# A change to a kernel

A Trainium2 kernel in raw Bass. Each change is traced through the code before it is run; then its result is given, and at the end why.

## The inputs

From the reference program:

~~~python
D_MODEL = 1024
BATCH = 1
SEQ = 1024
DEPTH = 1
D_MIX = 2 * D_MODEL
GLA_HEADS = 4
GLA_DV = D_MIX // 2
GLA_DK = GLA_DV // 2
GLA_HEAD_K = GLA_DK // GLA_HEADS
GLA_HEAD_V = GLA_DV // GLA_HEADS
GLA_GATE_RANK = 16
GLA_GATE_TAU = 16.0
GLA_CHUNK = 64
SSD_DINNER = D_MIX - GLA_DV
SSD_HEADDIM = 64
SSD_HEADS = SSD_DINNER // SSD_HEADDIM
SSD_GROUPS = 2
SSD_HPG = SSD_HEADS // SSD_GROUPS
SSD_STATE = 64
SSD_CONV = 4
SSD_CHUNK = 64
SSD_CONV_DIM = SSD_DINNER + 2 * SSD_GROUPS * SSD_STATE
IN_SIZES = (GLA_DK, GLA_DK, GLA_DV, GLA_DV, GLA_GATE_RANK, SSD_DINNER, SSD_CONV_DIM, SSD_HEADS)
D_IN_PROJ = GLA_DK * 2 + GLA_DV * 2 + GLA_GATE_RANK + SSD_DINNER + SSD_CONV_DIM + SSD_HEADS
MEM_LEN = 256
MEM_HEADS = 4
MEM_HEAD_DIM = D_MODEL // MEM_HEADS
PEER_HEADS = 8
PEER_N_KEYS = 128
PEER_EXPERTS = PEER_N_KEYS * PEER_N_KEYS
PEER_KEY_DIM = 128
PEER_HALF = PEER_KEY_DIM // 2
PEER_TOPK = 16
PEER_BLOCK = 64
DEEPNORM_ALPHA = (2.0 * DEPTH) ** 0.25
LN_EPS = 1e-5
~~~

The reference program's inputs, by name, type and shape:

~~~text
x: float32 [1, 1024, 1024]
mem: float32 [1, 256, 1024]
w_in: float32 [1, 1024, 5408]
gla_wg2: float32 [1, 16, 512]
gla_bg: float32 [1, 512]
gla_norm_g: float32 [1, 256]
ssd_conv_w: float32 [1, 4, 1280]
ssd_conv_b: float32 [1, 1280]
ssd_dt_bias: float32 [1, 16]
ssd_a_log: float32 [1, 16]
ssd_d: float32 [1, 16]
ssd_norm_g: float32 [1, 1024]
w_out: float32 [1, 2048, 1024]
ln1_g: float32 [1, 1024]
ln1_b: float32 [1, 1024]
ca_wq: float32 [1, 1024, 1024]
ca_wk: float32 [1, 1024, 1024]
ca_wv: float32 [1, 1024, 1024]
ca_wo: float32 [1, 1024, 1024]
ln2_g: float32 [1, 1024]
ln2_b: float32 [1, 1024]
peer_wq: float32 [1, 1024, 1024]
peer_keys: float32 [1, 2, 128, 64]
peer_u: float32 [1, 16384, 1024]
peer_v: float32 [1, 16384, 1024]
ln3_g: float32 [1, 1024]
ln3_b: float32 [1, 1024]
~~~

## The kernel

This version passes the check below. Parts that the changes do not touch are left out, as marked.

~~~python
from contextlib import ExitStack
import math
import concourse.bass as bass
from concourse import mybir
F32 = mybir.dt.float32
F32R = mybir.dt.float32r
U32 = mybir.dt.uint32
BF16 = mybir.dt.bfloat16
ALU = mybir.AluOpType
ACT = mybir.ActivationFunctionType
AX = mybir.AxisListType.X
P = 128
SEQ = 1024
D = 1024
TILES = SEQ // P
KC = D // P
MEM = 256
HEADS_CA = 4
MEM_SCALE = (D // HEADS_CA) ** -0.5
PHEADS = 8
NKEYS = 128
TOPK = 16
PICKS = PHEADS * TOPK
LAG = TOPK + 4
U_RING = 5
V_RING = 8
QUAD = 32
SIDE = 4
ALPHA = 2.0 ** 0.25
LN_EPS = 1e-5
LEAST = -3.0e38
GLA_BLOCKS = 4
# ... lines 33 to 38 stand in the diff
KINDS = 6
LEVELS = 7
RMS_EPS = 1e-6
MIX_STEPS = 3
FRONT_STEPS = 28
FIRST_STEPS = 22
BANDS = ((0, 2, 16), (2, 2, 8), (4, 4, 4), (8, 8, 2))
CELLS = sum(rows * width for _, rows, width in BANDS)
FIRST_HEADS = 3
FIRST_LATE = 39
CHUNKS = 40
GATES_CHUNK = 39
FRONT_STAGES = 58
STAGE_SLOTS = 24
CHUNK_SLOTS = 32
GATHERED = 6
DENSE = TILES - GATHERED
DT = DENSE * P
KEPT = 5
HALF_KEYS = NKEYS // 2
TOKENS = 8
GROUPS = DT // TOKENS
GROUP_TICKS = GROUPS // 2
HALF_TICKS = GROUP_TICKS + 2 * HALF_KEYS
STREAM = 3
TAIL_STEPS = 4
def allocators(nc, ctx):
    def sb(name, shape, dt):
        return ctx.enter_context(nc.sbuf_tensor(name, shape, dt))
    def psum(name, shape, dt):
        return ctx.enter_context(nc.psum_tensor(name, shape, dt))
    def sem(name):
        return ctx.enter_context(nc.semaphore(name))
    return sb, psum, sem
def project_inputs(nc, a, scanT_dram, nat_dram, scalars):
# ... lines 74 to 80 stand in the diff
        w_nat = sb("w_nat", [P, KC, 512], F32)
        w_nat_h = [sb(f"w_nat_high{i}", [P, KC, 512], F32R) for i in range(2)]
        w_nat_l = [sb(f"w_nat_low{i}", [P, KC, 512], F32R) for i in range(2)]
        wg2 = sb("wg2", [RANK, GLA_BLOCKS * P], F32)
# ... lines 85 to 94 stand in the diff
        dt_tmp = sb("dt_tmp", [P, 3, TILES * HEADS_SSD], F32)
        a_neg = sb("a_neg", [P, HEADS_SSD], F32)
        a_all = sb("a_all", [P, TILES * HEADS_SSD], F32)
        group = [psum(f"group{i}", [P, 1024], F32) for i in range(4)]
# ... lines 99 to 105 stand in the diff
        waits_passed = sem("pool1_waits_passed")
        low_ready, dt_made = sem("low_ready"), sem("dt_made")
        gate_made, gate_read = sem("gate_made"), sem("gate_read")
        tr_made, tr_read = sem("tr_made"), sem("tr_read")
        nat_made, nat_read = sem("nat_made"), sem("nat_read")
        staged = sem("staged")
        stored = [sem(f"stored{i}") for i in range(2)]
        conv_done = sem("conv_done")
        consts_made = sem("consts1_made")
        act_step, dve_step = sem("act1_step"), sem("dve1_step")
        dt_biased, dt_logged, a_ready, cs_made = sem("dt_biased"), sem("dt_logged"), sem("a_ready"), sem("cs_made")
        cs_exp_in, cs_exp_out = sem("cs_exp_in"), sem("cs_exp_out")
        gate_min, gate_log, gate_sum = sem("gate_min"), sem("gate_log"), sem("gate_sum")
        NQK = 2 * GLA_BLOCKS
        NTR = NQK + XBC_BLOCKS
        taps = small_cols[:, GLA_BLOCKS:GLA_BLOCKS + CONV * XBC_BLOCKS]
        NG, PAIRS = GLA_BLOCKS, TILES // 2
# ... lines 123 to 133 stand in the diff
                sp.dma_start(tri[:, :], a["tri"]).then_inc(given, 16)
                def next_tr(i, j):
                    sp.wait_ge(tr_split, 2 * (2 * i + j + 1))
                    sp.dma_start(w_tr[j][:, :, :], a["w_tr"][2 * i + 2 + j]).then_inc(tr_loaded[j], 16)
                def next_nat(n):
                    sp.wait_ge(nat_split, 2 * n)
                    sp.dma_start(w_nat[:, :, :], a["w_nat"][n]).then_inc(nat_loaded, 16)
                def store(dst, src_slot, count):
                    sp.wait_ge(staged, count + 1)
                    sp.dma_start(dst, stage[src_slot][:, :]).then_inc(stored[src_slot], 16)
                for j in range(2):
                    next_tr(0, j)
                for g in range(NG):
                    store(scanT_dram[g], 0, 2 * g)
                    store(scanT_dram[NTR + g], 1, 2 * g + 1)
                    next_tr(1 + g // 2, g % 2)
                sp.wait_ge(gate_sum, NG)
                sp.wait_ge(gate_made, NG)
                sp.dma_start(w_nat[:, :, :], a["w_nat"][0]).then_inc(nat_loaded, 16)
                with sp.Fori(NG // 2, NTR // 2 - 2) as i:
                    for j in range(2):
# ... lines 155 to 174 left out
            @block.gpsimd
            def _(pool):
                def split_tr(i, j):
                    first = isinstance(i, int) and i == 0
                    pool.wait_ge(tr_loaded[j], 16 * (i + 1))
                    if not first:
                        pool.wait_ge(tr_made, 2 * i + j - 1)
                    pool.sem_inc(waits_passed, 1)
                    pool.tensor_copy(w_tr_h[j][:, :, :], w_tr[j][:, :, :]).then_inc(tr_split, 1)
                    pool.wait_ge(tr_split, 2 * (2 * i + j) + 1)
                    pool.sem_inc(waits_passed, 1)
                    pool.tensor_tensor(w_tr_l[j][:, :, :], w_tr[j][:, :, :], w_tr_h[j][:, :, :].bitcast(F32),
                                       ALU.subtract).then_inc(tr_split, 1)
                def split_nat(kind, half):
                    n = 2 * kind + half
                    pool.wait_ge(nat_loaded, 16 * (n + 1))
                    if not (isinstance(kind, int) and kind == 0):
                        pool.wait_ge(nat_made, PAIRS * (n - 1))
                    pool.sem_inc(waits_passed, 1)
                    pool.tensor_copy(w_nat_h[half][:, :, :], w_nat[:, :, :]).then_inc(nat_split, 1)
                    pool.wait_ge(nat_split, 2 * n + 1)
# ... lines 196 to 203 stand in the diff
                pool.wait_ge(nat_loaded, 16)
                for b in range(NTR - 4, NTR):
                    split_tr(b // 2, b % 2)
                    ks = slice(4 * (b % 2), 4 * (b % 2) + 4)
                    if b < NTR - 2:
                        last = pool.tensor_copy(w_nat_h[0][:, ks, :], w_nat[:, ks, :])
                    else:
                        last = pool.tensor_tensor(w_nat_l[0][:, ks, :], w_nat[:, ks, :],
                                                  w_nat_h[0][:, ks, :].bitcast(F32), ALU.subtract)
                    if b % 2 == 1:
                        last.then_inc(nat_split, 1)
                    if b == NTR - 3:
                        pool.wait_ge(nat_split, 1)
                split_nat(0, 1)
                with pool.Fori(1, 3) as kind:
                    for half in range(2):
# ... lines 220 to 240 stand in the diff
                    return last
                def transposed(i, j):
                    pe.wait_ge(tr_split, 2 * (2 * i + j + 1))
                    if not (isinstance(i, int) and i == 0):
                        pe.wait_ge(tr_read, 2 * i + j - 1)
# ... lines 246 to 265 stand in the diff
                                         low[:, c * 512:(c + 1) * 512], start=True, stop=True)
                    last.then_inc(gate_made, 1)
                transposed(2, 1)
                with pe.Fori(3, NTR // 2) as i:
                    for j in range(2):
                        transposed(i, j)
                def natural(kind, half):
                    pe.wait_ge(nat_split, 2 * (2 * kind + half + 1))
                    for q in range(PAIRS):
                        count = (2 * kind + half) * PAIRS + q
                        if isinstance(count, int) and count < 2:
                            pe.wait_ge(tr_read, NTR)
                        else:
                            pe.wait_ge(nat_read, count - 1)
                        for e in range(2):
                            t = 2 * q + e
                            last = product(group[q % 2][:, e * 512:(e + 1) * 512],
                                           lambda p, k: (x_h, x_l)[p][:, k, t * P:(t + 1) * P],
                                           lambda p, k: (w_nat_h, w_nat_l)[p][half][:, k, :])
                        last.then_inc(nat_made, 1)
                for half in range(2):
                    natural(0, half)
                with pe.Fori(1, 3) as kind:
                    for half in range(2):
# ... lines 290 to 300 stand in the diff
                act.activation(dt_tmp[:, 1, :], dt_tmp[:, 1, :], ACT.Exp, scale=-1.0).then_inc(act_step, 1)
                act.wait_ge(act_step, 3)
                act.activation(dt_tmp[:, 1, :], dt_tmp[:, 1, :], ACT.Ln, bias=1.0).then_inc(dt_logged, 1)
                def gate(g):
                    act.wait_ge(gate_min, g + 1)
                    if g >= 2:
                        act.wait_ge(gate_sum, g - 1)
                    act.activation(conv[g % 2][:, :], low_ps[:, :], ACT.Abs,
                                   bias=small_cols[:, g:g + 1]).then_inc(act_step, 1)
                    act.wait_ge(act_step, 4 + 3 * g)
                    act.activation(conv[g % 2][:, :], conv[g % 2][:, :], ACT.Exp, scale=-1.0).then_inc(act_step, 1)
                    act.wait_ge(act_step, 5 + 3 * g)
                    act.activation(conv[g % 2][:, :], conv[g % 2][:, :], ACT.Ln, bias=1.0).then_inc(gate_log, 1)
                    act.wait_ge(gate_sum, g + 1)
                    if g >= 1:
                        act.wait_ge(stored[1], 16 * g)
                    act.activation(stage[1][:, :], padded[g % 2][:, CONV - 1:], ACT.Copy,
                                   scale=1.0 / GATE_TAU).then_inc(staged, 1)
                    act.wait_ge(staged, 2 * g + 2)
                    act.sem_inc(act_step, 1)
                def copy_out(i, j, scale):
                    act.wait_ge(tr_made, 2 * i + j + 1)
                    act.wait_ge(stored[j], 16 * (NG // 2 + i))
                    act.activation(stage[j][:, :], group[j][:, :], ACT.Copy, scale=scale).then_inc(staged, 1)
                    act.wait_ge(staged, NG + 2 * i + j + 1)
                    act.sem_inc(tr_read, 1)
                for g in range(NG):
# ... lines 328 to 330 left out
                    act.activation(stage[0][:, :], group[g % 2][:, :], ACT.Copy, scale=Q_SCALE).then_inc(staged, 1)
# ... lines 332 to 341 left out
                def convolved(i, j):
                    b = 2 * i + j
                    act.wait_ge(tr_made, NQK + b + 1)
                    act.activation(padded[j][:, CONV - 1:], group[j][:, :], ACT.Copy).then_inc(tr_read, 1)
                    act.wait_ge(conv_done, b + 1)
                    act.wait_ge(stored[j], 16 * ((NG + NQK) // 2 + i))
                    act.activation(stage[j][:, :], conv[j][:, :], ACT.Silu).then_inc(staged, 1)
                with act.Fori(0, XBC_BLOCKS // 2) as i:
                    for j in range(2):
                        convolved(i, j)
                def natural(kind, half, func):
                    for q in range(PAIRS):
                        count = (2 * kind + half) * PAIRS + q
                        act.wait_ge(nat_made, count + 1)
                        act.wait_ge(stored[q % 2], 16 * ((NG + NTR) // 2) + 32 * ((2 * kind + half) * (PAIRS // 2) + q // 2))
                        act.activation(stage[q % 2][:, :], group[q % 2][:, :], func).then_inc(staged, 1)
                        act.wait_ge(staged, NG + NTR + count + 1)
                        act.sem_inc(nat_read, 1)
                for half in range(2):
                    natural(0, half, ACT.Copy)
                with act.Fori(1, 3) as kind:
                    for half in range(2):
                        natural(kind, half, ACT.Silu)
            @block.vector
            def _(dve):
# ... lines 367 to 380 stand in the diff
                z3 = "p (t h) -> p t h"
                def per_head(row):
                    return row.unsqueeze(1).to_broadcast([P, TILES, HEADS_SSD])
                dve.tensor_tensor(dt_tmp[:, 0, :].rearrange(z3, h=HEADS_SSD),
                                  dt_ps[:, 0:TILES * HEADS_SSD].rearrange(z3, h=HEADS_SSD),
                                  per_head(small_rows[:, 0, :]), ALU.add).then_inc(dt_biased, 1)
                dve.memset(carry, 1.0).then_inc(dve_step, 1)
                dve.wait_ge(dve_step, 1)
                dve.memset(carry.rearrange("p (t u) -> p t u", u=P)[:, :, 0:1], 0.0).then_inc(consts_made, 1)
                dve.wait_ge(consts_made, 4)
                dve.wait_ge(dt_logged, 1)
                dve.wait_ge(dt_biased, 1)
                dve.scalar_tensor_tensor(dt_tmp[:, 2, :], dt_tmp[:, 0, :], 0.0, dt_tmp[:, 1, :], ALU.max,
                                         ALU.add).then_inc(dve_step, 1)
                dve.wait_ge(dve_step, 2)
                dt3 = dt_tmp[:, 2, :].rearrange(z3, h=HEADS_SSD)
                dve.tensor_copy(scalars[:, :, 1, :], dt3)
                dve.wait_ge(act_step, 1)
                dve.scalar_tensor_tensor(a_all[:, :].rearrange(z3, h=HEADS_SSD), dt3, -1.0,
                                         per_head(a_neg[:, :]), ALU.mult, ALU.mult).then_inc(a_ready, 1)
                dve.wait_ge(a_ready, 1)
                dve.tensor_copy(scalars[:, :, 0, :], a_all[:, :].rearrange(z3, h=HEADS_SSD))
                dve.wait_ge(cs_made, 1)
                cs = dt_ps[:, 512:512 + P].rearrange(z3, h=HEADS_SSD)
                total = dt_ps[:, 512 + P:512 + 2 * P].rearrange(z3, h=HEADS_SSD)
# ... lines 406 to 409 left out
                dve.tensor_tensor(scalars[:, :, 4, :], scalars[:, :, 5, :], cs, ALU.subtract).then_inc(cs_exp_in, 1)
                for g in range(NG):
# ... lines 412 to 415 left out
                    dve.tensor_scalar(t, low_ps[:, :], small_cols[:, g:g + 1], 0.0, ALU.add, ALU.min).then_inc(gate_min, 1)
                    dve.wait_ge(gate_min, g + 1)
                    dve.wait_ge(gate_log, g + 1)
                    dve.tensor_tensor(t, t, conv[g % 2][:, :], ALU.subtract).then_inc(gate_read, 1)
                    dve.wait_ge(gate_read, g + 1)
                    dve.tensor_tensor_scan(t, carry, t, 0.0, ALU.mult, ALU.add).then_inc(gate_sum, 1)
                dve.wait_ge(cs_exp_out, 1)
                dve.tensor_tensor(scalars[:, :, 4, :], scalars[:, :, 4, :], scalars[:, :, 1, :],
                                  ALU.mult)
                dve.wait_ge(staged, 2 * NG)
                for b in range(XBC_BLOCKS):
                    j = b % 2
                    dve.wait_ge(tr_read, NQK + b + 1)
                    if b >= 2:
                        dve.wait_ge(staged, NG + NQK + b - 1)
                    dve.tensor_scalar(conv[j][:, :], padded[j][:, 0:SEQ], taps[:, CONV * b:CONV * b + 1],
                                      small_cols[:, GLA_BLOCKS + CONV * XBC_BLOCKS + b:GLA_BLOCKS + CONV * XBC_BLOCKS + b + 1],
                                      ALU.mult, ALU.add).then_inc(dve_step, 1)
                    for tap in range(1, CONV):
                        dve.wait_ge(dve_step, 3 + 3 * b + tap)
                        last = dve.scalar_tensor_tensor(conv[j][:, :], padded[j][:, tap:tap + SEQ],
                                                        taps[:, CONV * b + tap:CONV * b + tap + 1],
                                                        conv[j][:, :], ALU.mult, ALU.add)
                        last.then_inc(dve_step if tap < CONV - 1 else conv_done, 1)
        with nc.Block() as block:
            @block.sync
            def _(sp):
# ... lines 443 to 449 stand in the diff
        sb, psum, sem = allocators(nc, ctx)
        w_out = sb("w_out", [P, 2 * KC, D], F32)
        ident = sb("ident2", [P, P], F32)
        tri = sb("tri2", [P, P], F32)
        ident16 = sb("ident16", [P, P], BF16)
        future16 = sb("future16", [P, P], BF16)
        level_mask = sb("level_mask", [P, LEVELS + 1, P], BF16)
        gainT = sb("gainT", [P, 2 * KC], F32)
        d_row = sb("d_row", [P, HEADS_SSD], F32)
        ln = sb("ln_rows1", [P, 2, D], F32)
        eps = sb("eps2", [P, 2], F32)
        qkb = sb("qkb", [P, 3, GLA_BLOCKS * P], F32)
        xsb = sb("xsb", [P, KC + 1, P], F32)
        cT = sb("cT", [P, 2, P], F32)
        v_in = sb("v_in", [P, D], F32)
        gate_in = sb("gate_in", [P, 2, D], F32)
        x_in = sb("x_in", [P, D], F32)
        expo = sb("expo", [P, LEVELS, GLA_BLOCKS * P], F32)
        q_lv = sb("q_lv", [P, LEVELS, GLA_BLOCKS * P], F32)
        k_lv = sb("k_lv", [P, LEVELS, GLA_BLOCKS * P], F32)
# ... lines 470 to 479 left out
        scal = sb("scal", [P, 2, KINDS, HEADS_SSD], F32)
# ... lines 481 to 483 left out
        decay = sb("decay", [P, HEADS_SSD, P], F32)
# ... lines 485 to 500 left out
        qkb_loaded, xsb_loaded, v_loaded, gate_loaded, x_loaded = (
# ... lines 502 to 522 left out
        def first(t):
            return isinstance(t, int) and t == 0
        def final(t):
            return isinstance(t, int) and t == TILES - 1
        with nc.Block() as block:
            @block.sync
            def _(sp):
# ... lines 530 to 546 left out
                def load_x(t):
                    sp.dma_start(x_in[:, :], a["x"][t]).then_inc(x_loaded, 16)
# ... lines 549 to 552 left out
                for dst, name in ((ident[:, :], "ident"), (tri[:, :], "tri"), (ident16[:, :], "ident16"), (future16[:, :], "future16"),
# ... lines 554 to 587 left out
            def _(pe):
                pe.wait_ge(consts, CONSTS)
                pe.wait_ge(zeros_made, 4)
                def turned(t, part):
                    src, ready = (o_sb, og_ready) if part == "OTa" else (y_sb, yg_ready)
                    pe.wait_ge(ready, t + 1)
                    for k in range(KC):
                        last = pe.transpose(place[part][:, k * P:(k + 1) * P], src[:, k * P:(k + 1) * P],
                                            ident[:, :])
# ... lines 597 to 608 left out
                def decays(t, s, g):
                    part = f"CS{g}"
                    for c in range(2):
# ... lines 612 to 614 left out
                        for q in range(4):
                            h = 8 * g + 4 * c + q
                            last = pe.matmul(place[part][:, c * 512 + q * P:c * 512 + (q + 1) * P],
                                             scal[:, s, 0, h:h + 1].to_broadcast([P, P]), tri[:, :],
                                             start=False, stop=(q == 3), skip_group_check=True)
                    last.then_inc(made[part], 1)
                def levels(t, h):
                    part = f"L{h}"
                    cols = slice(h * P, (h + 1) * P)
# ... lines 624 to 628 left out
                def body(t, s):
# ... lines 630 to 632 left out
                    for k in range(KC):
                        last = pe.transpose(place["X"][:, k * P:(k + 1) * P], xsb[:, k, :], ident[:, :])
# ... lines 635 to 642 left out
                    for h in range(GLA_BLOCKS):
                        pe.transpose(place["KB"][:, h * P:(h + 1) * P], k_end[:, h * P:(h + 1) * P], ident[:, :])
                    pe.transpose(place["KB"][:, 512:512 + P], xsb[:, KC, :], ident[:, :]).then_inc(made["KB"], 1)
# ... lines 646 to 651 left out
                    for g in range(2):
                        rows = slice(64 * g, 64 * g + 64)
# ... lines 654 to 674 left out
                    for h in range(GLA_BLOCKS):
                        e = slice(h * 256, (h + 1) * 256)
# ... lines 677 to 682 left out
                    for h in range(GLA_BLOCKS):
                        e = slice(h * 256, (h + 1) * 256)
# ... lines 685 to 689 left out
                    for c in range(2):
                        pe.matmul(place["YD"][:, c * 512:(c + 1) * 512], ident[:, :], skip[:, c * 512:(c + 1) * 512],
# ... lines 692 to 703 left out
                    for g in range(2):
                        rows = slice(64 * g, 64 * g + 64)
# ... lines 706 to 724 left out
            def _(act):
# ... lines 726 to 733 left out
                def body(t, s):
# ... lines 735 to 737 left out
                    act.activation(xs[:, :], place["X"][:, :], ACT.Copy).then_inc(read["X"], 1)
# ... lines 739 to 741 left out
                    act.activation(kb_nat[:, :], place["KB"][:, 0:5 * P], ACT.Copy).then_inc(read["KB"], 1)
# ... lines 743 to 752 left out
                    for h in range(GLA_BLOCKS):
                        e = slice(h * 256, (h + 1) * 256)
# ... lines 755 to 760 left out
                    for g in range(2):
                        e = slice(g * 512, (g + 1) * 512)
# ... lines 763 to 777 left out
                def turned_scaled(t, part):
                    j = KC if part == "OTb" else 0
                    act.wait_ge(made[part], t)
                    for k in range(KC):
                        last = act.activation(mixT[:, j + k, :], place[part][:, k * P:(k + 1) * P],
                                              ACT.Copy, scale=gainT[:, j + k:j + k + 1])
# ... lines 784 to 795 left out
            def _(dve):
# ... lines 797 to 803 left out
                def exponents(t):
                    dve.wait_ge(qkb_loaded, 48 * (t + 1))
                    for lv in range(LEVELS):
# ... lines 807 to 809 left out
                        dve.tensor_tensor(e[:, :, 0, :], ref, b[:, :, 0, :], ALU.subtract)
                        dve.tensor_tensor(e[:, :, 1, :], b[:, :, 1, :], ref, ALU.subtract)
                    b = qkb[:, 2, :].rearrange("p (h u) -> p h u", u=P)
                    dve.tensor_tensor(exp_end[:, :].rearrange("p (h u) -> p h u", u=P),
                                      b[:, :, P - 1:P].to_broadcast([P, GLA_BLOCKS, P]), b,
                                      ALU.subtract).then_inc(expo_in, 1)
# ... lines 816 to 827 left out
                def norm_first(t):
                    dve.wait_ge(made["OUT"], t)
                    dve.wait_ge(x_loaded, 16 * t)
# ... lines 831 to 839 left out
                def norm_second(t):
# ... lines 841 to 844 left out
                    dve.tensor_scalar(x_in[:, :], x_in[:, :], moments[:, 0:1], lstd[:, 1:2], ALU.subtract,
# ... lines 846 to 850 left out
                def body(t, s):
# ... lines 852 to 858 left out
                    def each(kind, width, rows=slice(0, P), hs=slice(0, HEADS_SSD)):
# ... lines 860 to 878 left out
                    dve.tensor_tensor(heads(skip[:, :], 64), heads(xs[:, :], 64),
                                      d_row[:, :].unsqueeze(2).to_broadcast([P, HEADS_SSD, 64]),
# ... lines 881 to 892 left out
                    for h in range(GLA_BLOCKS):
                        e = slice(h * 256, (h + 1) * 256)
# ... lines 895 to 900 left out
                    for h in range(GLA_BLOCKS):
                        e = slice(h * 256, (h + 1) * 256)
# ... lines 903 to 919 left out
                    sides = [slice(64 * g, 64 * g + 64) for g in range(2)]
                    for g, rows in enumerate(sides):
                        last = dve.tensor_tensor(heads(hstate[rows, :], 64), heads(hstate[rows, :], 64),
                                                 each(5, 64, rows, slice(8 * g, 8 * g + 8)), ALU.mult)
# ... lines 924 to 932 left out
                    for g in range(2):
                        e = slice(g * 512, (g + 1) * 512)
# ... lines 935 to 946 left out
def retrieval_constants(sb, sem):
    return dict(pwq=sb("pwq", [P, KC, D], F32), keys=sb("keys", [P, NKEYS], F32), ident=sb("ident3", [P, P], F32),
                iota=sb("iota3", [P, NKEYS + TOPK], F32), ln=sb("ln_rows3", [P, 4, D], F32), h1=sb("h1_tile", [P, D], F32),
                consts_loaded=sem("consts3_loaded"), pwq_loaded=sem("pwq_loaded"), h1_loaded=sem("h1_loaded"))
def build_memory_tables(nc, a, h1_dram, tables, kept):
    with ExitStack() as ctx:
        sb, psum, sem = allocators(nc, ctx)
# ... lines 954 to 971 left out
        with nc.Block() as block:
            @block.sync
            def _(sp):
                sp.dma_start(mem_sb[:, :, :], a["memT"]).then_inc(piece_loaded[0][0], 16)
                for i, name in enumerate(("wk", "wv")):
                    for b in range(N_PIECES):
                        cols = slice(b * D // N_PIECES, (b + 1) * D // N_PIECES)
# ... lines 979 to 983 left out
                for dst, src in ((kept["ident"][:, :], a["ident"]), (kept["iota"][:, :], a["iota"]),
# ... lines 985 to 1025 left out
            def _(act):
                for g in range(2 * N_PROJ + 2 * KC):
                    act.wait_ge(group_done, g + 1)
                    act.activation(destination(g), groups[g % 4][:, :], ACT.Copy).then_inc(group_copied, 1)
def attend_and_retrieve(nc, h1_dram, h2_dram, peer_u, peer_uT, peer_v, out, tables, kept):
    with ExitStack() as ctx:
        sb, psum, sem = allocators(nc, ctx)
        pwq, keys, ident, iota, ln, h1, consts_loaded, pwq_loaded, h1_loaded = (
            kept[k] for k in ("pwq", "keys", "ident", "iota", "ln", "h1", "consts_loaded", "pwq_loaded", "h1_loaded"))
# ... lines 1035 to 1160 left out
        with nc.Block() as block:
# ... lines 1162 to 1262 left out
            def _(pe):
# ... lines 1264 to 1280 left out
                def to_T(source):
                    for k in range(KC):
                        last = pe.transpose(small[:, k * P:(k + 1) * P], source[:, k * P:(k + 1) * P], ident[:, :])
# ... lines 1284 to 1342 left out
                def turn_dense():
                    pe.wait_ge(dense_loaded, 16)
                    pe.wait_ge(keyscores_ready, TILES)
                    for e, to in enumerate((small[:, :], wide[:, 0:D])):
                        for k in range(KC):
                            last = pe.transpose(to[:, k * P:(k + 1) * P], dense_h2[:, e, k * P:(k + 1) * P], ident[:, :])
                    last.then_inc(dense_turned, 1)
                    pe.wait_ge(picks_ready, DENSE)
                    for w, kind in enumerate((idx_v, gates_v, idx)):
                        for e in range(DENSE):
                            at = D + w * DT + e * P
                            last = pe.transpose(wide[:, at:at + P], kind[:, (GATHERED + e) % KEPT, :].bitcast(F32),
                                                ident[:, :])
# ... lines 1356 to 1427 left out
            def _(act):
# ... lines 1429 to 1439 left out
                def spread(t, s, n):
# ... lines 1441 to 1448 left out
                    act.activation(spread_w[:, g % V_RING, :], comb[:, :], ACT.Copy,
                                   scale=w_v[:, h % 2, j:j + 1]).then_inc(diag_ready, 1)
                def front(f, s, n):
                    if n == 2:
# ... lines 1453 to 1455 left out
                        act.activation(work[:, D:2 * D], small[:, :],
                                       ACT.Copy).then_inc(h1T_ready, 1)
# ... lines 1458 to 1464 left out
                    if n == 20:
                        act.wait_ge(probsT_made, f + 1)
                        act.activation(probsT, small[:, :], ACT.Copy).then_inc(probsT_ready, 1)
# ... lines 1468 to 1471 left out
                    if n == 40:
                        act.wait_ge(h2T_made, f + 1)
                        act.activation(work[:, D:2 * D], small[:, :],
                                       ACT.Copy).then_inc(h2T_ready, 1)
                    if n == 51:
                        act.wait_ge(pq_made, f + 1)
                        act.activation(work[:, 3 * D:4 * D], small[:, :],
                                       ACT.Copy).then_inc(pq_ready, 1)
                    if n == 56:
                        act.wait_ge(keyscores_made, f + 1)
                        for c in range(2):
                            last = act.activation(scores[:, c * D:(c + 1) * D], wide[:, c * D:(c + 1) * D], ACT.Copy)
# ... lines 1484 to 1488 left out
                def turned_dense():
                    act.wait_ge(dense_turned, 1)
                    for e, source in enumerate((small[:, :], wide[:, 0:D])):
                        last = act.activation(dense_hT[:, :, e * P:(e + 1) * P],
                                              source.rearrange("p (k t) -> p k t", k=KC), ACT.Copy)
                    last.then_inc(dense_ready, 1)
                    act.wait_ge(picks_turned, 1)
                    act.activation(picksT, wide[:, D:D + 3 * DT].rearrange("p (w t) -> p w t", w=3),
                                   ACT.Copy).then_inc(picksT_ready, 1)
                def keep_chosen(b, q):
# ... lines 1499 to 1501 left out
                    act.activation(chosen[:, :, q * TOKENS:(q + 1) * TOKENS],
                                   small[:, q % 2 * 512:(q % 2 + 1) * 512].rearrange("p (t i) -> p i t", t=TOKENS),
                                   ACT.Copy).then_inc(chosen_ready, 1)
# ... lines 1505 to 1527 left out
                def body(t, s):
                    for n in range(PICKS):
# ... lines 1530 to 1543 left out
                        f, chunks = chunks_at(slot)
                        if 33 in chunks:
# ... lines 1546 to 1560 left out
            def _(dve):
# ... lines 1562 to 1585 left out
                def norm_apply(to, x, which, step, at):
                    dve.reciprocal(rstd[:, which:which + 1], std[:, which:which + 1]).then_inc(step, 1)
                    dve.wait_ge(step, at)
                    dve.tensor_scalar(x, x, moments[:, which, 0:1], rstd[:, which:which + 1],
                                      ALU.subtract, ALU.mult).then_inc(step, 1)
# ... lines 1591 to 1593 left out
                    return dve.tensor_tensor(to, x, ln[:, 2 * which + 1, :], ALU.add)
# ... lines 1595 to 1609 left out
                def front(f, s, n):
# ... lines 1611 to 1629 left out
                    if n == 34:
# ... lines 1631 to 1633 left out
                        dve.tensor_scalar(pre2, pre2, moments[:, 0, 0:1], rstd[:, 0:1], ALU.subtract,
# ... lines 1635 to 1642 left out
                def regroup(to, source):
                    for r in range(SIDE):
                        for c in range(SIDE):
                            last = dve.tensor_copy(
                                to[r * QUAD:(r + 1) * QUAD, :].rearrange("p (b c) -> p b c", c=SIDE)[:, :, c],
                                source[c * QUAD:(c + 1) * QUAD, :].rearrange("p (b r) -> p b r", r=SIDE)[:, :, r])
                    return last
                def top_picks(f, s, at, c, hs, turn):
                    link = link_from(at)
                    G, h0, h1 = len(hs), hs[0], hs[-1] + 1
                    picks = slice(h0 * TOPK, h1 * TOPK)
# ... lines 1654 to 1664 left out
                    def raw(q):
                        return slice(q * NKEYS, (q + 1) * NKEYS)
                    def cell(g):
                        return slice(g * CELLS, (g + 1) * CELLS)
# ... lines 1669 to 1730 left out
                    if c == 31:
# ... lines 1732 to 1739 left out
                        dve.tensor_tensor(gexp[:, h0:h1, :], best[:, h0:h1, :],
                                          best[:, h0:h1, 0:1].to_broadcast([P, G, TOPK]),
                                          ALU.subtract).then_inc(gate_logits, 1)
                        dve.tensor_copy(vals[:, h0:h1, 0:1], vidx_f[:, h0:h1, 0:1])
                        dve.tensor_tensor(vals[:, h0:h1, 1:TOPK], vidx_f[:, h0:h1, 1:TOPK],
                                          vidx_f[:, h0:h1, 0:TOPK - 1], ALU.subtract)
# ... lines 1746 to 1824 left out
                for c in range(SIDE):
                    rows = slice(c * QUAD, (c + 1) * QUAD)
                    dve.tensor_copy(comb[rows, :], ident[rows, rows]).then_inc(comb_ready, 1)
# ... lines 1828 to 1831 left out
                def body(t, s):
                    for n in range(PICKS):
# ... lines 1834 to 1848 left out
                        f, chunks = chunks_at(slot)
                        for c in chunks:
# ... lines 1851 to 1865 left out
def program(nc, a, out):
    scanT = nc.dram_tensor("scanT_dram", (2 * GLA_BLOCKS + XBC_BLOCKS + GLA_BLOCKS, P, SEQ), F32).ap()
    nat = nc.dram_tensor("nat_dram", (3, TILES, P, D), F32).ap()
    h1 = nc.dram_tensor("h1_dram", (TILES, P, D), F32).ap()
    h2 = nc.dram_tensor("h2_dram", (TILES, P, D), F32).ap()
    with ExitStack() as ctx:
        sb, psum, sem = allocators(nc, ctx)
        scalars = sb("scalars", [P, TILES, KINDS, HEADS_SSD], F32)
        project_inputs(nc, a, scanT, nat, scalars)
        mix_tokens(nc, a, scanT, nat, scalars, h1)
    with ExitStack() as ctx:
        sb, psum, sem = allocators(nc, ctx)
        tables = sb("memory_tables", [P, 2, KC, D], F32)
        kept = retrieval_constants(sb, sem)
        build_memory_tables(nc, a, h1, tables, kept)
        attend_and_retrieve(nc, h1, h2, a["u"], a["uT"], a["v"], out, tables, kept)
def kernel(**inputs):
    import numpy as np
    import concourse.bacc as _bacc
    from concourse import mybir as _mybir
    from concourse.bass_utils import run_bass_kernel_spmd as _run
    x = {k: np.asarray(v) for k, v in inputs.items()}
    def chunks(w):
        return w.reshape(-1, P, w.shape[-1]).transpose(1, 0, 2)
    def rows(*v):
        return np.broadcast_to(np.stack(v)[None], (P, len(v), v[0].shape[-1]))
    def columns(v):
        return v.reshape(-1, P).T
    w_in = x["w_in"][0]
# ... lines 1895 to 1900 stand in the diff
    firsts, pair = [], 0
    for _, count, width in BANDS:
        firsts += [pair + width * i for i in range(count)]
        pair += count * width
    import ml_dtypes
# ... lines 1906 to 1912 stand in the diff
        "small_cols": np.concatenate([columns(x["gla_bg"][0]),
                                      x["ssd_conv_w"][0].T.reshape(XBC_BLOCKS, P, CONV).transpose(1, 0, 2)
                                      .reshape(P, -1), columns(x["ssd_conv_b"][0])], 1),
        "small_rows": rows(x["ssd_dt_bias"][0], x["ssd_a_log"][0]),
        "tri": (u[:, None] <= u[None]).astype(np.float32),
        "ident16": np.eye(P, dtype=ml_dtypes.bfloat16),
        "future16": np.where(u[:, None] > u[None], -1e30, 0.0).astype(ml_dtypes.bfloat16),
        "level_mask": np.stack(masks, 1).astype(ml_dtypes.bfloat16),
        "gainT": columns(np.concatenate([np.tile(x["gla_norm_g"][0], GLA_BLOCKS), x["ssd_norm_g"][0]])),
        "d_row": np.broadcast_to(x["ssd_d"][0], (P, HEADS_SSD)),
        "ln1": rows(x["ln1_g"][0], x["ln1_b"][0]),
        "w_out": chunks(x["w_out"][0]),
        "memT": chunks(x["mem"][0].T),
        "wk": chunks(x["ca_wk"][0]), "wqT": chunks(x["ca_wq"][0].T), "wv": chunks(x["ca_wv"][0]),
        "wo": chunks(x["ca_wo"][0]), "peer_wq": chunks(x["peer_wq"][0]),
        "keysT": x["peer_keys"][0].transpose(0, 2, 1).reshape(P, NKEYS),
        "u": x["peer_u"][0], "v": x["peer_v"][0],
        "uT": x["peer_u"][0].reshape(NKEYS, NKEYS, KC, P).transpose(0, 3, 2, 1),
        "ln": rows(x["ln2_g"][0], x["ln2_b"][0], x["ln3_g"][0], x["ln3_b"][0]),
        "ident": np.eye(P, dtype=np.float32),
        "iota": np.broadcast_to(np.concatenate([np.arange(NKEYS), firsts]).astype(np.float32), (P, NKEYS + TOPK)),
# ... lines 1934 to 1936 left out
    for name, v in given.items():
        v = np.ascontiguousarray(v)
        arrays[f"in_{name}_dram"] = v
        args[name] = nc.dram_tensor(f"in_{name}_dram", v.shape, _mybir.dt.from_np(v.dtype), kind="ExternalInput").ap()
# ... lines 1941 to 1943 left out
    return r.results[0]["out_0_dram"].reshape(1, SEQ, D)
~~~

## The check

Each version is built for the chip and then run in the instruction-level simulator with its race detector on. The run must end, and the outputs must be finite and agree with the reference within bounds. A version can fail by a data race, a semaphore race, a deadlock, NaN or inf, wrong values, a read of memory that it has not written, or a refusal by the build. The simulator fills memory that was never written with NaN and refuses most reads of bytes that still belong to an earlier tile. The race detector takes semaphore waits and drains, with what follows from them, as order. Queue order serves between TensorE's matmuls and transposes, except in the row-tile case below; on another engine it does not order a compute instruction's write after an earlier compute instruction's read, whatever the distance. It also counts as data races, when nothing orders them, two engines on one PSUM bank and 32-partition quadrant, reads included; two matmuls from different row tiles of one tiling mode into one bank and quadrant; and two Pool instructions in which different Q7 cores both read or both write the same 16 partitions, the cores being counted from each operand's start partition. A wait on an engine's compute instruction covers its earlier compute instructions. Most reads of SBUF or PSUM bytes last written under another tensor's name are refused, padding included.

## Change 1, to the kernel above

~~~diff
--- before.py
+++ after.py
@@ -33,6 +33,8 @@
 GATE_TAU = 16.0
 Q_SCALE = P ** -0.5
 RANK = 16
+LOWS = 64
+DT_ROW = 32
 HEADS_SSD = 16
 XBC_BLOCKS = 10
 CONV = 4
@@ -74,7 +76,7 @@
     with ExitStack() as ctx:
         sb, psum, sem = allocators(nc, ctx)
         x_h, x_l = sb("x_high", [P, KC, SEQ], F32R), sb("x_low", [P, KC, SEQ], F32R)
-        w_low = sb("w_low", [P, KC, 2, RANK], F32)
+        w_low = sb("w_low", [P, KC, LOWS], F32)
         w_tr = [sb(f"w_tr{i}", [P, KC, P], F32) for i in range(2)]
         w_tr_h = [sb(f"w_tr_high{i}", [P, KC, P], F32R) for i in range(2)]
         w_tr_l = [sb(f"w_tr_low{i}", [P, KC, P], F32R) for i in range(2)]
@@ -85,10 +87,14 @@
         small_cols = sb("small_cols", [P, GLA_BLOCKS + 5 * XBC_BLOCKS], F32)
         small_rows = sb("small_rows", [P, 2, HEADS_SSD], F32)
         tri = sb("tri1", [P, P], F32)
+        ident = sb("ident1", [P, P], F32)
         ones = sb("ones1", [P, P], F32)
         early = w_nat[:, :, :].rearrange("p k n -> p (k n)")
         carry = early[:, 0:SEQ]
         low = early[0:RANK, SEQ:2 * SEQ]
+        dt_rows = slice(DT_ROW, DT_ROW + HEADS_SSD)
+        dt_low = early[dt_rows, SEQ:2 * SEQ]
+        w_low_h, w_low_l = w_nat_h[1][:, :, 0:LOWS], w_nat_l[1][:, :, 0:LOWS]
         stage = [sb(f"stage{i}", [P, SEQ], F32) for i in range(2)]
         padded = [sb(f"padded{i}", [P, SEQ + CONV - 1], F32) for i in range(2)]
         conv = [sb(f"conv{i}", [P, SEQ], F32) for i in range(2)]
@@ -99,7 +105,8 @@
         low_ps, dt_ps = group[2], group[3]
         x_raw = [early[:, i * SEQ:(i + 1) * SEQ] for i in range(4)] + [t[:, :] for t in stage + conv]
         given = sem("given1")
-        x_loaded = [sem(f"x_loaded{i}") for i in range(2)]
+        x_loaded = [sem(f"x_loaded{i}") for i in range(KC)]
+        w_low_loaded, w_low_split, low_made = sem("w_low_loaded"), sem("w_low_split"), sem("low_made")
         x_split, tr_split, nat_split = sem("x_split"), sem("tr_split"), sem("nat_split")
         tr_loaded = [sem(f"tr_loaded{i}") for i in range(2)]
         nat_loaded = sem("nat_loaded")
@@ -123,11 +130,13 @@
         with nc.Block() as block:
             @block.sync
             def _(sp):
-                sp.dma_start(w_low[:, :, :, :], a["w_low"]).then_inc(given, 16)
+                sp.dma_start(w_tr[0][:, :, :], a["w_tr"][0]).then_inc(tr_loaded[0], 16)
                 for k in range(KC):
-                    sp.dma_start(x_raw[k], a["xT"][:, k, :]).then_inc(x_loaded[k // 4], 16)
-                for j in range(2):
-                    sp.dma_start(w_tr[j][:, :, :], a["w_tr"][j]).then_inc(tr_loaded[j], 16)
+                    sp.dma_start(x_raw[k], a["xT"][:, k, :]).then_inc(x_loaded[k], 16)
+                    if k == 1:
+                        sp.dma_start(w_low[:, :, :], a["w_low"]).then_inc(w_low_loaded, 16)
+                sp.dma_start(w_tr[1][:, :, :], a["w_tr"][1]).then_inc(tr_loaded[1], 16)
+                sp.dma_start(ident[:, :], a["ident"]).then_inc(given, 16)
                 sp.dma_start(wg2[:, :], a["wg2"]).then_inc(given, 16)
                 sp.dma_start(small_cols[:, :], a["small_cols"]).then_inc(given, 16)
                 sp.dma_start(small_rows[:, :, :], a["small_rows"]).then_inc(given, 16)
@@ -196,8 +205,12 @@
                     pool.sem_inc(waits_passed, 1)
                     pool.tensor_tensor(w_nat_l[half][:, :, :], w_nat[:, :, :], w_nat_h[half][:, :, :].bitcast(F32),
                                        ALU.subtract).then_inc(nat_split, 1)
-                for j in range(2):
-                    split_tr(0, j)
+                split_tr(0, 0)
+                pool.wait_ge(w_low_loaded, 16)
+                pool.tensor_copy(w_low_h, w_low[:, :, :]).then_inc(w_low_split, 1)
+                pool.wait_ge(w_low_split, 1)
+                pool.tensor_tensor(w_low_l, w_low[:, :, :], w_low_h.bitcast(F32), ALU.subtract).then_inc(w_low_split, 1)
+                split_tr(0, 1)
                 with pool.Fori(1, NTR // 2 - 2) as i:
                     for j in range(2):
                         split_tr(i, j)
@@ -220,21 +233,11 @@
                         split_nat(kind, half)
             @block.tensor
             def _(pe):
-                pe.wait_ge(given, 80)
-                for k in range(KC):
-                    if k % 4 == 0:
-                        pe.wait_ge(x_loaded[k // 4], 64)
-                    for c in range(2):
-                        pe.matmul(low_ps[0:RANK, c * 512:(c + 1) * 512], w_low[:, k, 0, :],
-                                  x_raw[k][:, c * 512:(c + 1) * 512], start=(k == 0), stop=(k == KC - 1))
-                for t in range(TILES):
-                    for k in range(KC):
-                        last = pe.matmul(dt_ps[:, t * RANK:(t + 1) * RANK], x_raw[k][:, t * P:(t + 1) * P],
-                                         w_low[:, k, 1, :], start=(k == 0), stop=(k == KC - 1))
-                last.then_inc(dt_made, 1)
-                def product(to, stationary, moving):
+                def product(to, stationary, moving, early=False):
                     terms = ((0, 0), (0, 1), (1, 0))
                     for k in range(KC):
+                        if early:
+                            pe.wait_ge(x_split, 2 * (k + 1))
                         for n, (p, q) in enumerate(terms):
                             last = pe.matmul(to, stationary(p, k), moving(q, k), start=(k == 0 and n == 0),
                                              stop=(k == KC - 1 and n == 2))
@@ -246,20 +249,32 @@
                     for c in range(2):
                         last = product(group[j][:, c * 512:(c + 1) * 512],
                                        lambda p, k: (w_tr_h, w_tr_l)[p][j][:, k, :],
-                                       lambda q, k: (x_h, x_l)[q][:, k, c * 512:(c + 1) * 512])
+                                       lambda q, k: (x_h, x_l)[q][:, k, c * 512:(c + 1) * 512],
+                                       isinstance(i, int) and i + j + c == 0)
                     last.then_inc(tr_made, 1)
-                pe.wait_ge(x_split, 2 * KC)
-                for j in range(2):
-                    transposed(0, j)
-                pe.wait_ge(a_ready, 1)
-                pe.wait_ge(consts_made, 4)
-                pe.matmul(dt_ps[:, 512:512 + P], tri[:, :], a_all[:, :], start=True, stop=True)
-                pe.matmul(dt_ps[:, 512 + P:512 + 2 * P], ones[:, :], a_all[:, :], start=True,
-                          stop=True).then_inc(cs_made, 1)
-                pe.wait_ge(low_ready, 1)
+                transposed(0, 0)
+                pe.wait_ge(w_low_split, 2)
+                for c in range(2):
+                    last = product(low_ps[0:LOWS, c * 512:(c + 1) * 512], lambda p, k: (w_low_h, w_low_l)[p][:, k, :],
+                                   lambda q, k: (x_h, x_l)[q][:, k, c * 512:(c + 1) * 512])
+                last.then_inc(low_made, 1)
+                transposed(0, 1)
+                pe.wait_ge(given, 80)
+                pe.wait_ge(low_ready, 2)
+                for t in range(TILES):
+                    last = pe.transpose(dt_ps[:, t * HEADS_SSD:(t + 1) * HEADS_SSD], dt_low[:, t * P:(t + 1) * P],
+                                        ident[dt_rows, dt_rows])
+                last.then_inc(dt_made, 1)
                 for g in range(NG):
                     if g >= 1:
                         transposed((g + 1) // 2, (g + 1) % 2)
+                    if g == 1:
+                        pe.wait_ge(a_ready, 1)
+                        pe.wait_ge(consts_made, 4)
+                        pe.matmul(dt_ps[:, 512:512 + P], tri[:, :], a_all[:, :], start=True, stop=True)
+                        pe.matmul(dt_ps[:, 512 + P:512 + 2 * P], ones[:, :], a_all[:, :], start=True,
+                                  stop=True).then_inc(cs_made, 1)
+                    if g >= 1:
                         pe.wait_ge(gate_read, g)
                     for c in range(2):
                         last = pe.matmul(low_ps[:, c * 512:(c + 1) * 512], wg2[:, g * P:(g + 1) * P],
@@ -290,11 +305,12 @@
                         natural(kind, half)
             @block.scalar
             def _(act):
+                act.wait_ge(low_made, 1)
+                act.wait_ge(x_split, 2 * KC)
+                act.activation(low[:, :], low_ps[0:RANK, :], ACT.Copy).then_inc(low_ready, 1)
+                act.activation(dt_low, low_ps[dt_rows, :], ACT.Copy).then_inc(low_ready, 1)
                 act.wait_ge(given, 80)
                 act.activation(a_neg[:, :], small_rows[:, 1, :], ACT.Exp).then_inc(act_step, 1)
-                act.wait_ge(dt_made, 1)
-                act.wait_ge(x_split, 2 * KC)
-                act.activation(low[:, :], low_ps[0:RANK, :], ACT.Copy).then_inc(low_ready, 1)
                 act.wait_ge(dt_biased, 1)
                 act.activation(dt_tmp[:, 1, :], dt_tmp[:, 0, :], ACT.Abs).then_inc(act_step, 1)
                 act.wait_ge(act_step, 2)
@@ -367,14 +383,12 @@
                 dve.memset(ones[:, :], 1.0).then_inc(consts_made, 1)
                 for j in range(2):
                     dve.memset(padded[j][:, 0:CONV - 1], 0.0).then_inc(consts_made, 1)
-                for half in range(2):
-                    dve.wait_ge(x_loaded[half], 64)
-                    for k in range(4 * half, 4 * half + 4):
-                        dve.tensor_copy(x_h[:, k, :], x_raw[k]).then_inc(x_split, 1)
-                    dve.wait_ge(x_split, KC * half + 4)
-                    for k in range(4 * half, 4 * half + 4):
-                        dve.tensor_tensor(x_l[:, k, :], x_raw[k], x_h[:, k, :].bitcast(F32),
-                                          ALU.subtract).then_inc(x_split, 1)
+                for k in range(KC):
+                    dve.wait_ge(x_loaded[k], 16)
+                    dve.tensor_copy(x_h[:, k, :], x_raw[k]).then_inc(x_split, 1)
+                    dve.wait_ge(x_split, 2 * k + 1)
+                    dve.tensor_tensor(x_l[:, k, :], x_raw[k], x_h[:, k, :].bitcast(F32),
+                                      ALU.subtract).then_inc(x_split, 1)
                 dve.wait_ge(x_split, 2 * KC)
                 dve.wait_ge(given, 80)
                 dve.wait_ge(dt_made, 1)
@@ -443,7 +457,7 @@
                 for done in (gate_min, gate_log, gate_sum, cs_exp_in, cs_exp_out, dt_biased, dt_logged, a_ready, cs_made,
                              act_step, dve_step, consts_made, conv_done, staged, nat_made, nat_read, tr_made, tr_read,
                              gate_made, gate_read, low_ready, dt_made, *stored, *x_loaded, *tr_loaded, nat_loaded,
-                             x_split, tr_split, nat_split, given, waits_passed):
+                             x_split, tr_split, nat_split, given, waits_passed, w_low_loaded, w_low_split, low_made):
                     sp.sem_clear(done)
 def mix_tokens(nc, a, scanT_dram, nat_dram, scalars, h1_dram):
     with ExitStack() as ctx:
@@ -1895,6 +1909,9 @@
     q0, k0, v0, r0, g0, z0, c0, t0 = 0, 512, 1024, 2048, 3072, 3088, 4112, 5392
     w_tr = np.concatenate([w_in[:, q0:v0], w_in[:, c0:t0]], 1)
     w_nat = np.concatenate([w_in[:, v0:g0], w_in[:, z0:c0]], 1)
+    w_low = np.zeros((D, LOWS), w_in.dtype)
+    w_low[:, 0:RANK] = w_in[:, g0:g0 + RANK]
+    w_low[:, DT_ROW:DT_ROW + HEADS_SSD] = w_in[:, t0:t0 + HEADS_SSD]
     u = np.arange(P)
     masks = [((u[None] >> lv) % 2 == 1) & ((u[:, None] >> lv) == (u[None] >> lv) - 1) for lv in range(LEVELS)]
     masks.append(u[:, None] == u[None])
@@ -1906,7 +1923,7 @@
     given = {
         "x": x["x"].reshape(TILES, P, D),
         "xT": chunks(x["x"][0].T),
-        "w_low": np.stack([chunks(w_in[:, g0:g0 + RANK]), chunks(w_in[:, t0:t0 + RANK])], 2),
+        "w_low": chunks(w_low),
         "w_tr": np.stack([chunks(w_tr[:, i:i + P]) for i in range(0, w_tr.shape[1], P)]),
         "w_nat": np.stack([chunks(w_nat[:, i:i + 512]) for i in range(0, w_nat.shape[1], 512)]),
         "wg2": x["gla_wg2"][0],
~~~

### Trace

1. Diff, in order.
- New constants: LOWS=64, DT_ROW=32.
- `w_low` becomes [128,8,64] F32; `ident1` is added.
- `dt_low` is w_nat partitions 32–47, columns 1024–2047. `w_low_h`/`w_low_l` are the first 64 columns of each k-row of `w_nat_high1`/`w_nat_low1`.
- `x_loaded` becomes eight semaphores; `w_low_loaded`, `w_low_split`, `low_made` are new.
- SP: w_tr[0] first, x per chunk, w_low after k=1, then w_tr[1], then ident on `given`.
- Pool: a w_low split stands between split_tr(0,0) and (0,1).
- PE: the fp32 low and dt products go; a 64-row F32R product and eight transposes come in; the cs matmuls move to g==1.
- ACT copies low and dt_low first. DVE splits x chunk by chunk.
- The clear list and host w_low change.

2. Counts and space. `given` receives ident, wg2, small_cols, small_rows and tri: 5·16=80, matching every `wait_ge(given, 80)`. Each `x_loaded[k]` has one DMA and a wait of 16. Bytes per partition: x 65536, w_low 2048, w_tr family 24576, w_nat family 81920, wg2 2048, small_cols 216, small_rows 128, tri/ident/ones 1536, stage 8192, padded 8216, conv 8192, dt_tmp 1536, a_neg 64, a_all 512, scalars 3072. The sum is 207792 against about 212,800 (the Trainium skill's SBUF page gives about 208 KiB usable). It fits with about 5,000 left. PSUM is unchanged at eight banks.

3. Does the early product read x before it is split? DVE increments x_split twice per k. PE waits `2 * (k + 1)`: 2 at k=0, 10 at k=4, 16 at k=7. All increments come from DVE, and a wait on an engine's compute instruction covers its earlier compute instructions, so a count of 10 means chunks 0–4 are complete. Only i=j=c=0 uses these waits; every later product follows the wait for 16. Inside DVE, `wait_ge(x_split, 2 * k + 1)` separates each copy from its subtract.

4. The w_low halves. Pool waits `w_low_loaded` 16, copies, waits w_low_split 1, subtracts; PE waits 2. Could Pool later overwrite them while PE reads? `split_nat(0, 1)` has no nat_made wait. However, preceding split_tr calls with b up to NTR-1 wait tr_made as high as NTR-2, and the low product precedes transposed(0,1) on PE. A tr_made of 2 already covers it. The b-loop writes only index 0 of w_nat_h/l. Both Pool operands start at partition 0, so each core keeps its own partitions. These two waits have no `sem_inc(waits_passed, 1)`, but no printed line waits on that semaphore.

5. The low product. Output `low_ps[0:LOWS, ...]` is 64 partitions by 512 columns, one bank per c, with start at k=0,n=0. Zero columns in host w_low make rows 16–31 and 48–63 zero, so nothing unset is computed. Host shape `chunks(w_low)` is (128,8,64), matching the tile. Rows 0–15 hold the gate inputs and 32–47 the dt inputs. ACT waits low_made and x_split 16, then writes `low` and `dt_low`. Those bytes are x_raw[1]; its only remaining reader is DVE, done at x_split 16. Their tensor name stays w_nat. ACT's input and output both start at partition 32 for dt_low.

6. The transposes. `dt_low[:, t*P:(t+1)*P]` is [16,128] at partition 32 and `ident[dt_rows, dt_rows]` is the matching [16,16] identity. The output is [128,16] at columns 16t, the old layout of dt_ps. The skill's TensorE page allows row position 32 taken from operand start partitions. Is there a row-tile conflict? The gate matmuls use row 0 with K=16, but write low_ps banks 4–5; these transposes write bank 6; the cs matmuls write bank 7 with K=128. No pair of different row tiles shares a bank. Each transpose clears bits but leaves other columns' data, and none of them accumulates.

7. Overwrites of low_ps. Gate matmul g=0 writes it after `pe.wait_ge(low_ready, 2)`, which covers both ACT reads. For g≥1, `gate_read` still stands before the matmul. DVE's read of bank 6 overlaps only PE writes to other banks. SP reloads w_nat after gate_made NG, which covers PE's reads of low and dt_low.

8. Removed waits. PE's opening `given` wait and x_loaded waits go with the x_raw reads; ident, wg2 and tri are first read after the new given wait. Stage and conv hold x_raw[4..7], but ACT's first writes there follow x_split 16. ACT keeps its act_step order: a_neg 1, Abs 2, Exp 3, then gate counts from 4.

9. Does moving cs_made create a cycle? DVE waits cs_made before its gate loop. PE now issues cs after transposed(1,0), which waits tr_split 6 and tr_read 1. tr_split 6 needs Pool split_tr(1,0): tr_loaded[0]=32 (SP released at tr_split 2) and tr_made≥1, both available. tr_read 1 comes from ACT's g=0 pass. If ACT ran all of gate(0) first, it would wait gate_min, hence DVE, hence cs_made: a cycle.

10. Which comes first? gate(g) ends by waiting `staged` 2g+2 after one own increment, so the printed stage[0] copy must already have made 2g+1. SP's `store(scanT_dram[g], 0, 2 * g)` agrees. Thus the g=0 copy precedes gate(0). The matching tr_read increment lies in omitted lines 332–341; copy_out places it right after its staged wait. The order there cannot be read, so this remains the residual risk.

11. The rest of the start. PE transposed(0,0) → low → ACT copies → PE transposes → DVE dt_biased → ACT Ln → DVE a_ready. PE's g=0 gate matmul needs nothing from DVE beyond `x_split`. At g==1, a_ready and consts_made 4 come from DVE before its cs_made wait, and ACT's Ln precedes its g loop. No loop closes among printed lines. The clear list gains all three new semaphores and keeps `*x_loaded`.

12. Weighing. No printed fault was found. The riskiest new access is the reuse of w_nat_high1/low1 for w_low, closed by the tr_made waits in split_tr before split_nat(0,1). The one open point is a deadlock if ACT releases tr_read only after gate(0); the copy's forced position makes that unlikely. The forecast is a pass.

Verdict before the run: it passes the check (chance of passing: 84 in 100).

### Result

The version passed the check. It also gave the right result on a Trainium2 chip.

## Why change 1 passed

A near version deadlocked:

~~~text
DeadlockException: Deadlock detected!
simulate(): machine quiescent with 16 timeline(s) still parked — deadlock:
  core 0 I-1808: parked on SemWait { wait: SyncWait { sync_type: semaphore, id: 140, ant_name: Some("gate_min"), wait_mode: sem_ge_imm, wait_value: Some(1), wait_reg: None }, receive_overhead_ns: 8 }
  core 0 I-2139: parked on SemWait { wait: SyncWait { sync_type: semaphore, id: 137, ant_name: Some("cs_made"), wait_mode: sem_ge_imm, wait_value: Some(1), wait_reg: None }, receive_overhead_ns: 7 }
[cut]
~~~

From that version to this one:

~~~diff
--- before.py
+++ after.py
@@ -269,5 +269,4 @@
                     if g >= 1:
                         transposed((g + 1) // 2, (g + 1) % 2)
-                        pe.wait_ge(gate_read, g)
                     if g == 1:
                         pe.wait_ge(a_ready, 1)
@@ -276,4 +275,6 @@
                         pe.matmul(dt_ps[:, 512 + P:512 + 2 * P], ones[:, :], a_all[:, :], start=True,
                                   stop=True).then_inc(cs_made, 1)
+                    if g >= 1:
+                        pe.wait_ge(gate_read, g)
                     for c in range(2):
                         last = pe.matmul(low_ps[:, c * 512:(c + 1) * 512], wg2[:, g * P:(g + 1) * P],
~~~

The change could most easily have broken on the place of `cs_made` inside the `g` loop. DVE executes `dve.wait_ge(cs_made, 1)` before its gate loop, and only that loop increments `gate_min` and `gate_read`. PE must therefore issue the two cs matmuls before it waits for any `gate_read`. In this version the second `if g >= 1:` holds `pe.wait_ge(gate_read, g)` after the matmul that does `.then_inc(cs_made, 1)`. At g=1 PE needs `a_ready` and four `consts_made`, all made by DVE before its `cs_made` wait, so the chain ends. The wait still stands before the g=1 gate matmul overwrites `low_ps`.

The near version put that wait directly after `transposed(...)`. PE then needs `gate_read` 1 before it makes `cs_made`, while DVE needs `cs_made` before it makes `gate_read`. The message shows `cs_made` waited for at 1, which is DVE's printed wait, and `gate_min` at 1, which is likely ACT in gate(0). PE's own entry is cut off; by the code it likely sits on `gate_read`.

The deciding rule comes from the code: a wait must not precede, on its queue, an increment that its own producer needs. Before the change, the cs matmuls stood ahead of the loop.

The trace in hindsight. The forecast was right. Steps 9 and 11 decided it: DVE's order, `cs_made` before the gate loop, and the g==1 inputs `a_ready` and `consts_made` 4 coming earlier from DVE. The trace did not test `gate_read` against `cs_made`: step 7 used that wait only as a guard for `low_ps`, and step 12 named the w_nat reuse as riskiest instead. Step 9's feared cycle through `cs_made` is close to the near version's, but with the `tr_read` edge in place of `gate_read`. Step 10 rested on omitted lines for the `tr_read` increment; the pass settles that doubt, since a run that ends shows PE got past it.

To carry over. When a matmul that signals another engine is moved into a loop, list every wait that now stands ahead of it on its queue, and check that none needs an increment which the signalled engine makes only after that signal.
